# A change to a kernel

A Trainium2 kernel in Tile. Each change is traced through the code before it is run; then its result is given, and at the end why.

## The reference

~~~python
import numpy as np
def setup_inputs():
    B, N = 8, 2176
    return {
        "a": np.random.randn(B, N, N).astype(np.float32),
        "b": np.random.randn(B, N, N).astype(np.float32),
    }
def reference(a, b):
    prod = np.matmul(a, b)
    traces = np.diagonal(prod, axis1=1, axis2=2).sum(axis=-1)
    return traces.astype(np.float32)
import numpy as _np_drawn
_drawn = setup_inputs
def setup_inputs():
    _np_drawn.random.seed(228853995)
    return _drawn()
~~~

## The kernel

This version passes the check below.

~~~python
from contextlib import ExitStack
import concourse.bass as bass
import concourse.tile as tile
from concourse import mybir
from concourse._compat import with_exitstack
class Counted:
    def __init__(self, nc, name):
        self.sem, self.count = nc.alloc_semaphore(name), 0
    def by(self, ins, n=1):
        ins.then_inc(self.sem, n)
        self.count += n
        return self.count
@with_exitstack
def kernel_body(
    ctx: ExitStack,
    tc: tile.TileContext,
    a: bass.AP,
    b: bass.AP,
    out: bass.AP,
):
    nc = tc.nc
    P = 128
    BATCH, N, N2 = a.shape
    assert N == N2 and N % P == 0
    NT = N // P
    SIX, FIVE = 6, 5
    TWICE = 2 * SIX
    assert TWICE + FIVE == NT
    LAST = BATCH - 1
    bf16 = mybir.dt.bfloat16
    f32 = mybir.dt.float32
    MUL, ADD = mybir.AluOpType.mult, mybir.AluOpType.add
    SLOTS = 3
    HALF = 8 * P
    const = ctx.enter_context(tc.tile_pool(name="const", bufs=1))
    big = ctx.enter_context(tc.tile_pool(name="big", bufs=1))
    psum = ctx.enter_context(tc.tile_pool(name="psum", bufs=1, space=bass.MemoryType.PSUM))
    at = big.tile([P, NT, N], bf16, tag="at")
    a_six = big.tile([P, TWICE, N], bf16, tag="a_six")
    b_six = big.tile([P, TWICE, N], bf16, tag="b_six")
    five = big.tile([P, FIVE, N], bf16, tag="five")
    identity32 = const.tile([P, P], f32, tag="identity32")
    identity16 = const.tile([P, P], bf16, tag="identity16")
    ones = const.tile([P, 1], f32, tag="ones")
    sums = const.tile([P, 2 * LAST], f32, tag="sums")
    late = const.tile([P, 8], f32, tag="late")
    diagonal = const.tile([P, P], bf16, tag="diagonal")
    result = const.tile([P, BATCH], f32, tag="result")
    slots = [psum.tile([P, 8, P], f32, tag=f"aT{k}", name=f"aT{k}") for k in range(SLOTS)]
    trace_ps = psum.tile([P, P], f32, tag="trace")
    total = psum.tile([1, 2 * LAST + 1], f32, tag="total")
    groups = [(0, SIX), (SIX * P, SIX), (TWICE * P, FIVE)]
    def tiles_of(rows, start, m):
        words = rows.bitcast(f32)
        dst = at[:, :, start:start + P * m].rearrange("q v (p r) -> q v p r", r=m)
        pairs, singles = [], []
        for first, bm in groups:
            v = first // P
            if bm % 2 == 0:
                for t in range(bm // 2):
                    pairs.append((v + 2 * t, first // 2 + t, bm // 2))
            else:
                singles += [(v + r, first + r, bm) for r in range(bm)]
        for v, c0, step in pairs:
            yield (
                [(f32, r, words[:, r, c0:c0 + step * (P - 1) + 1:step]) for r in range(m)],
                dst[:, v:v + 2, :, :],
                lambda ps: ps[:, 0:m, :].bitcast(bf16).rearrange("q r (p s) -> q s p r", s=2),
            )
        each = 16 // m
        for at0 in range(0, len(singles), each):
            some = singles[at0:at0 + each]
            yield (
                [
                    (bf16, n * m + r, rows[:, r, c0:c0 + step * (P - 1) + 1:step])
                    for n, (_, c0, step) in enumerate(some) for r in range(m)
                ],
                dst[:, some[0][0]:some[0][0] + len(some), :, :],
                lambda ps, k=len(some): ps.bitcast(bf16).rearrange("q a b -> q (a b)")[
                    :, 0:k * m * P
                ].rearrange("q (n r p) -> q n p r", r=m, p=P),
            )
    six_tiles = [
        t for g in range(2)
        for t in tiles_of(a_six[:, g * SIX:(g + 1) * SIX, :], g * SIX * P, SIX)
    ]
    five_tiles = list(tiles_of(five, TWICE * P, FIVE))
    tiles = five_tiles + six_tiles
    EACH, HEAD = len(tiles), len(five_tiles)
    SECOND = HEAD + len(six_tiles) // 2
    on_vector = [n for n in range(EACH) if n % 4 == 3]
    on_scalar = [n for n in range(EACH) if n % 4 != 3]
    def flat(t):
        return t.rearrange("p r k -> p (r k)")
    def six(src):
        return src[0:TWICE * P, :].rearrange("(g p r) k -> p g (r k)", g=2, r=SIX)
    def rows_of(src, start, m, r0, r1):
        return src[start:start + P * m, :].rearrange("(p r) k -> p (r k)", r=m)[:, r0 * N:r1 * N]
    by_twos = "p (g r) k -> p g (r k)"
    def last_b(v):
        if v < TWICE:
            return b_six[:, v, :]
        return five[:, v - TWICE, :]
    class Piece:
        def __init__(self, v0, v1, lo=0, hi=N, parts=((0, P),)):
            self.v0, self.v1, self.lo, self.hi, self.parts = v0, v1, lo, hi, parts
            t, base = (b_six, 0) if v0 < TWICE else (five, TWICE)
            start, m = next((s, m) for s, m in groups if s <= v0 * P < s + m * P)
            r0, r1 = v0 - start // P, v1 - start // P
            assert r1 <= m and (v1 - v0 == 1 or (lo, hi) == (0, N))
            self.dst = flat(t[:, v0 - base:v1 - base, :])[:, lo:hi + (v1 - v0 - 1) * N]
            src = b[LAST, start:start + P * m, :].rearrange("(p r) k -> p (r k)", r=m)
            self.src = src[:, r0 * N + lo:(r1 - 1) * N + hi]
    pieces = [
        Piece(0, 6), Piece(6, 10), Piece(10, 12), Piece(12, 14), Piece(14, 15, parts=((0, 8), (8, 120), (120, P))),
        Piece(15, 16),
        Piece(16, 17, 6 * P, N), Piece(16, 17, 2 * P, 6 * P), Piece(16, 17, 0, 2 * P),
    ]
    shares = [
        (0, N, 0), (0, N, 0), (0, 0, 7), (0, 0, 6), (0, N, 0), (HALF, N, 2),
        (6 * P, 11 * P, 0), (0, 0, 0), (0, 0, 0),
    ]
    words, middle = flat(b_six[:, 0:2, :].bitcast(f32)), N // 2
    nc.scalar.dma_start(out=words, in_=rows_of(a[0], TWICE * P, FIVE, 0, 1))
    nc.scalar.copy(out=five[:, 0, :middle], in_=words[:, :middle])
    nc.vector.tensor_copy(out=five[:, 0, middle:], in_=words[:, middle:])
    with tc.tile_critical(no_gpsimd_drain=True) as section:
        def counted(name):
            return Counted(nc, name)
        d_a6, d_a5, d_b6, d_b5 = (counted(f"load_{x}") for x in ("a6", "a5", "b6", "b5"))
        d_half = [counted(f"half{g}") for g in range(2)]
        d_late = [counted(f"late{n}") for n in range(len(pieces))]
        zeros, ready = counted("zeros"), counted("ready")
        moved, made = nc.alloc_semaphore("moved"), nc.alloc_semaphore("made")
        free = [nc.alloc_semaphore(f"free{k}") for k in range(SLOTS)]
        scalar_done, vector_done = counted("scalar_done"), counted("vector_done")
        product, early, added = counted("product"), counted("early"), counted("added")
        parts, summed, resulted = counted("parts"), counted("summed"), counted("resulted")
        stored, idle = counted("stored"), nc.alloc_semaphore("idle")
        gp = nc.gpsimd
        arrivals = []
        def fetch(count, dst, src, opens=0):
            reached = count.by(gp.dma_start(out=dst, in_=src), 16)
            if opens:
                arrivals.append((count.sem, reached, opens))
        for n in range(BATCH):
            if n == 0:
                fetch(d_a5, flat(five[:, 1:FIVE, :]), rows_of(a[0], TWICE * P, FIVE, 1, FIVE), 1)
            else:
                gp.wait_ge(product.sem, 2 * n - 1)
                fetch(d_a5, flat(five), rows_of(a[n], TWICE * P, FIVE, 0, FIVE), 1)
                gp.wait_ge(made, EACH * n)
            if n < LAST:
                fetch(d_a6, a_six.rearrange(by_twos, g=2), six(a[n]), 2)
            else:
                for g in range(2):
                    fetch(
                        d_half[g], flat(a_six[:, g * SIX:(g + 1) * SIX, :]),
                        rows_of(a[n], g * SIX * P, SIX, 0, SIX), 1,
                    )
            if n == 0:
                tc.wait_critical_data_deps()
                gp.wait_ge(zeros.sem, 2)
                for t in (identity32, identity16):
                    ready.by(gp.affine_select(
                        out=t, in_=t, compare_op=mybir.AluOpType.not_equal, fill=1.0, base=0,
                        pattern=[[-1, P]], channel_multiplier=1,
                    ))
            if n < LAST:
                gp.wait_ge(made, EACH * n + HEAD)
                fetch(d_b5, flat(five), rows_of(b[n], TWICE * P, FIVE, 0, FIVE))
                if n:
                    gp.wait_ge(product.sem, 2 * n)
                fetch(d_b6, b_six.rearrange(by_twos, g=2), six(b[n]))
                continue
            gp.wait_ge(product.sem, 2 * n)
            for k, piece in enumerate(pieces):
                if piece.v0 == TWICE:
                    gp.wait_ge(made, EACH * n + HEAD)
                for p0, p1 in piece.parts:
                    fetch(d_late[k], piece.dst[p0:p1], piece.src[p0:p1])
        for _ in range(20):
            gp.sem_inc(idle)
        gp.drain()
        sp = nc.sync
        for sem, reached, opens in arrivals:
            sp.wait_ge(sem, reached)
            sp.sem_inc(moved, opens)
        pe = nc.tensor
        pe.wait_ge(ready.sem, 3)
        for k in range(SLOTS):
            pe.sem_inc(free[k])
        with pe.Fori(0, BATCH):
            for n, (moves, _, _) in enumerate(tiles):
                if n in (0, HEAD, SECOND):
                    pe.wait_ge(moved, 1).then_inc(moved, -1)
                ps = slots[n % SLOTS]
                pe.wait_ge(free[n % SLOTS], 1).then_inc(free[n % SLOTS], -1)
                for dtype, place, src in moves:
                    if dtype == f32:
                        last = pe.transpose(ps[:, place, :], src, identity32)
                    else:
                        ps16 = ps.bitcast(bf16).rearrange("q a b -> q (a b)")
                        last = pe.transpose(ps16[:, place * P:(place + 1) * P], src, identity16)
                last.then_inc(made, 1)
        pe.wait_ge(product.sem, 2 * LAST)
        early.by(pe.matmul(total[:, 0:2 * LAST], ones, sums, start=True, stop=True))
        pe.wait_ge(scalar_done.sem, BATCH)
        pe.wait_ge(vector_done.sem, BATCH)
        work = []
        for k, (piece, (lo, hi, more)) in enumerate(zip(pieces, shares)):
            mine = []
            for v in range(piece.v0, piece.v1):
                row = last_b(v)
                for c in range(piece.lo, piece.hi, P):
                    if not lo <= c < hi:
                        mine.append((k, at[:, v, c:c + P], row[:, c:c + P]))
            work += mine
            if more:
                x = at[:, piece.v1 - 1, :]
                work += [(k, x[:, 0:P], x[:, 0:4 * P])] * more
        waited, real = -1, [w for w in work if w[2].shape[-1] == P]
        for w in work:
            k, x, y = w
            if k != waited:
                pe.wait_ge(d_late[k].sem, d_late[k].count)
                waited = k
            if y.shape[-1] == P:
                ins = pe.matmul(trace_ps, x, y, start=w is real[0], stop=w is real[-1])
            else:
                pe.matmul(slots[0][:, 0:4, :], x, y, start=True, stop=True)
        added.by(ins)
        act = nc.scalar
        for n in range(BATCH):
            for t in on_scalar:
                _, dst, view = tiles[t]
                if t == on_scalar[0] and n:
                    act.wait_ge(product.sem, 2 * n)
                act.wait_ge(made, EACH * n + t + 1)
                ins = act.copy(out=dst, in_=view(slots[t % SLOTS]))
                if t != on_scalar[-1]:
                    ins.then_inc(free[t % SLOTS], 1)
                else:
                    scalar_done.by(ins)
        dve = nc.vector
        ready.by(dve.memset(ones, 1.0))
        for t in (identity32, identity16):
            zeros.by(dve.memset(t, 0.0))
        def multiply_reduce(x, y, acc, out=None):
            return dve.tensor_tensor_reduce(
                out=x if out is None else out, in0=x, in1=y, scale=1.0, scalar=0.0,
                op0=MUL, op1=ADD, accum_out=acc,
            )
        for n in range(BATCH):
            for t in on_vector:
                _, dst, view = tiles[t]
                if t == on_vector[0] and n:
                    dve.wait_ge(product.sem, 2 * n)
                dve.wait_ge(made, EACH * n + t + 1)
                ins = dve.tensor_copy(out=dst, in_=view(slots[t % SLOTS]))
                if t != on_vector[-1]:
                    ins.then_inc(free[t % SLOTS], 1)
                else:
                    vector_done.by(ins)
            dve.wait_ge(vector_done.sem, n + 1).then_inc(free[on_vector[-1] % SLOTS], 1)
            dve.wait_ge(scalar_done.sem, n + 1).then_inc(free[on_scalar[-1] % SLOTS], 1)
            if n == LAST:
                continue
            for k, (load, t, v0) in enumerate(((d_b5, five, TWICE), (d_b6, b_six, 0))):
                dve.wait_ge(load.sem, 16 * (n + 1))
                product.by(multiply_reduce(
                    flat(at[:, v0:v0 + t.shape[1], :]), flat(t), sums[:, 2 * n + k:2 * n + k + 1],
                ))
        dve.wait_ge(early.sem, 1)
        dve.reduce_sum(
            out=result[:1, 0:LAST],
            in_=total[:, 0:2 * LAST].rearrange("o (b n) -> o b n", n=2),
            axis=mybir.AxisListType.X,
        )
        cols = 0
        for k, (piece, (lo, hi, _)) in enumerate(zip(pieces, shares)):
            if hi > lo:
                dve.wait_ge(d_late[k].sem, d_late[k].count)
                t, base = (b_six, 0) if piece.v0 < TWICE else (five, TWICE)
                if piece.v1 - piece.v0 > 1:
                    x = flat(at[:, piece.v0:piece.v1, :])
                    y = flat(t[:, piece.v0 - base:piece.v1 - base, :])
                else:
                    x, y = at[:, piece.v0, lo:hi], last_b(piece.v0)[:, lo:hi]
                parts.by(multiply_reduce(x, y, late[:, cols:cols + 1]))
                cols += 1
        dve.wait_ge(added.sem, 1)
        parts.by(multiply_reduce(identity32, trace_ps, late[:, cols:cols + 1], out=diagonal))
        cols += 1
        for c in range(cols):
            pe.wait_ge(parts.sem, c + 1)
            ins = pe.matmul(
                total[:, 2 * LAST:], ones, late[:, c:c + 1], start=c == 0, stop=c == cols - 1,
            )
        summed.by(ins)
        dve.wait_ge(summed.sem, 1)
        resulted.by(dve.tensor_copy(out=result[:1, LAST:], in_=total[:, 2 * LAST:]))
        sp.wait_ge(resulted.sem, 1)
        stored.by(sp.dma_start(
            out=out.rearrange("(a b) -> a b", a=1), in_=result[:1, :],
        ), 16)
    landed = sp.to_reg(16)
    awaited = sp.wait_ge(stored.sem, landed).then_inc(stored.sem, 1)
    tc.add_manual_dep(
        awaited.ins, section.name,
        mybir.DependencyInfo(mybir.DependencyClass.NoSync, mybir.DependencyReason.DATA),
    )
_INS = ['a', 'b']
_OUTS = [((8,), 'float32')]
def kernel(**inputs):
    import numpy as _np
    import concourse.bacc as _bacc
    import concourse.tile as _tile
    from concourse import mybir as _mybir
    from concourse.bass_utils import run_bass_kernel_spmd as _run
    nc = _bacc.Bacc("TRN2", target_bir_lowering=False, num_devices=1)
    arrays, args = {}, []
    for name in _INS:
        a = _np.ascontiguousarray(inputs[name])
        if a.dtype.kind in "iu":
            a = a.astype(_np.int64)
        arrays[f"in_{name}_dram"] = a
        args.append(nc.dram_tensor(f"in_{name}_dram", a.shape, _mybir.dt.from_np(a.dtype), kind="ExternalInput").ap())
    for i, (shape, dtype) in enumerate(_OUTS):
        dt = _mybir.dt.from_np(_np.dtype(dtype))
        args.append(nc.dram_tensor(f"out_{i}_dram", shape, dt, kind="ExternalOutput").ap())
    with _tile.TileContext(nc) as tc:
        kernel_body(tc, *args)
    r = _run(nc, [arrays], core_ids=[0])
    got = tuple(r.results[0][f"out_{i}_dram"] for i in range(len(_OUTS)))
    return got[0]
~~~

## The check

Each version is built for the chip and then run in the instruction-level simulator with its race detector on. The run must end, and the outputs must be finite and agree with the reference within bounds. A version can fail by a data race, a semaphore race, a deadlock, NaN or inf, wrong values, a read of memory that it has not written, or a refusal by the build. The simulator fills memory that was never written with NaN and refuses most reads of bytes that still belong to an earlier tile. Tile gives a tile its slot at its first write; tiles of one tag take their slots in the order in which the code first writes them, while other ready work may be reordered; a deadlock over slots is found when the kernel is built.

## Change 1, to the kernel above

~~~diff
--- before.py
+++ after.py
@@ -44,10 +44,11 @@
     ones = const.tile([P, 1], f32, tag="ones")
     sums = const.tile([P, 2 * LAST], f32, tag="sums")
     late = const.tile([P, 8], f32, tag="late")
-    diagonal = const.tile([P, P], bf16, tag="diagonal")
+    diagonals = [const.tile([h, h], bf16, tag=f"diagonal{h}", name=f"diagonal{h}") for h in (P, P // 2)]
     result = const.tile([P, BATCH], f32, tag="result")
     slots = [psum.tile([P, 8, P], f32, tag=f"aT{k}", name=f"aT{k}") for k in range(SLOTS)]
     trace_ps = psum.tile([P, P], f32, tag="trace")
+    near_ps = slots[1][:P // 2, 0, :P // 2]
     total = psum.tile([1, 2 * LAST + 1], f32, tag="total")
     groups = [(0, SIX), (SIX * P, SIX), (TWICE * P, FIVE)]
     def tiles_of(rows, start, m):
@@ -116,9 +117,10 @@
         Piece(15, 16),
         Piece(16, 17, 6 * P, N), Piece(16, 17, 2 * P, 6 * P), Piece(16, 17, 0, 2 * P),
     ]
+    NEAR = len(pieces) - 2
     shares = [
         (0, N, 0), (0, N, 0), (0, 0, 7), (0, 0, 6), (0, N, 0), (HALF, N, 2),
-        (6 * P, 11 * P, 0), (0, 0, 0), (0, 0, 0),
+        (7 * P, 11 * P, 0), (0, 0, 0), (0, 0, 0),
     ]
     words, middle = flat(b_six[:, 0:2, :].bitcast(f32)), N // 2
     nc.scalar.dma_start(out=words, in_=rows_of(a[0], TWICE * P, FIVE, 0, 1))
@@ -134,7 +136,8 @@
         moved, made = nc.alloc_semaphore("moved"), nc.alloc_semaphore("made")
         free = [nc.alloc_semaphore(f"free{k}") for k in range(SLOTS)]
         scalar_done, vector_done = counted("scalar_done"), counted("vector_done")
-        product, early, added = counted("product"), counted("early"), counted("added")
+        product, early = counted("product"), counted("early")
+        added = [counted(f"added{x}") for x in range(2)]
         parts, summed, resulted = counted("parts"), counted("summed"), counted("resulted")
         stored, idle = counted("stored"), nc.alloc_semaphore("idle")
         gp = nc.gpsimd
@@ -209,27 +212,33 @@
         pe.wait_ge(vector_done.sem, BATCH)
         work = []
         for k, (piece, (lo, hi, more)) in enumerate(zip(pieces, shares)):
-            mine = []
+            wide = P if k < NEAR else P // 2
             for v in range(piece.v0, piece.v1):
                 row = last_b(v)
-                for c in range(piece.lo, piece.hi, P):
+                for c in range(piece.lo, piece.hi, wide):
                     if not lo <= c < hi:
-                        mine.append((k, at[:, v, c:c + P], row[:, c:c + P]))
-            work += mine
+                        acc = trace_ps if k < NEAR else near_ps
+                        work.append((k, acc, at[:, v, c:c + wide], row[:, c:c + wide]))
             if more:
                 x = at[:, piece.v1 - 1, :]
-                work += [(k, x[:, 0:P], x[:, 0:4 * P])] * more
-        waited, real = -1, [w for w in work if w[2].shape[-1] == P]
+                work += [(k, None, x[:, 0:P], x[:, 0:4 * P])] * more
+        waited = -1
+        ends = [
+            (next(w for w in work if w[1] is acc), next(w for w in work[::-1] if w[1] is acc))
+            for acc in (trace_ps, near_ps)
+        ]
         for w in work:
-            k, x, y = w
+            k, acc, x, y = w
             if k != waited:
                 pe.wait_ge(d_late[k].sem, d_late[k].count)
                 waited = k
-            if y.shape[-1] == P:
-                ins = pe.matmul(trace_ps, x, y, start=w is real[0], stop=w is real[-1])
-            else:
+            if acc is None:
                 pe.matmul(slots[0][:, 0:4, :], x, y, start=True, stop=True)
-        added.by(ins)
+                continue
+            first, final = ends[k >= NEAR]
+            ins = pe.matmul(acc, x, y, start=w is first, stop=w is final)
+            if w is final:
+                added[k >= NEAR].by(ins)
         act = nc.scalar
         for n in range(BATCH):
             for t in on_scalar:
@@ -289,13 +298,20 @@
                     x, y = at[:, piece.v0, lo:hi], last_b(piece.v0)[:, lo:hi]
                 parts.by(multiply_reduce(x, y, late[:, cols:cols + 1]))
                 cols += 1
-        dve.wait_ge(added.sem, 1)
-        parts.by(multiply_reduce(identity32, trace_ps, late[:, cols:cols + 1], out=diagonal))
-        cols += 1
+        heights = [P] * cols
+        for done, acc, diagonal in zip(added, (trace_ps, near_ps), diagonals):
+            h = acc.shape[0]
+            dve.wait_ge(done.sem, 1)
+            parts.by(multiply_reduce(
+                identity32[:h, :h], acc, late[:h, cols:cols + 1], out=diagonal,
+            ))
+            heights.append(h)
+            cols += 1
         for c in range(cols):
             pe.wait_ge(parts.sem, c + 1)
             ins = pe.matmul(
-                total[:, 2 * LAST:], ones, late[:, c:c + 1], start=c == 0, stop=c == cols - 1,
+                total[:, 2 * LAST:], ones[:heights[c]], late[:heights[c], c:c + 1],
+                start=c == 0, stop=c == cols - 1,
             )
         summed.by(ins)
         dve.wait_ge(summed.sem, 1)
~~~

### Trace

1. The hunks in order:
- `diagonal` becomes two const tiles, bf16 [128,128] and [64,64], with separate tags. `near_ps = slots[1][:P // 2, 0, :P // 2]` is a view of a transpose slot.
- `NEAR = len(pieces) - 2`. Share 6 changes from `(6 * P, 11 * P, 0)` to `(7 * P, 11 * P, 0)`.
- `added` becomes two counters, added0 and added1.
- Work items gain an accumulator. Pieces 7 and 8 use 64-column blocks into `near_ps`. Start and stop come from `ends`.
- The tail reduces two accumulators. `heights` sets the partition count of each final matmul.

2. Tiles and space. Each `tag=f"diagonal{h}"` is distinct (diagonal128, diagonal64), so no slot is shared. SBUF grows by 128 bytes per partition. The big tiles take 73984 + 52224 + 52224 + 21760 = 200192 bytes and the const tiles little over 1 KiB. That leaves roughly 11 KiB below 208 KiB, so growth is not the question. PSUM gains no tile: three slots of two banks, trace and total make eight.

3. `near_ps` is sliced before anything is written to `slots[1]`. Does that bind the wrong bytes? It is a symbolic view of the tile, like `dst = at[:, :, ...]`, which is also built (through `list(tiles_of(...))`) before the critical section. The integer index leaves shape [64,64]: 256 bytes per partition in the first bank of slot 1.

4. Coverage of the last batch. There are 9 pieces, so NEAR is 7. Piece 6 covers row tile 16, columns 6P to 17P. PE takes c = 6P and 11P to 16P; Vector takes 7P to 11P through `at[:, piece.v0, lo:hi]`. Together that is every column once. Piece 7 gives c = 256, 320, ..., 704: eight blocks. Piece 8 gives c = 0, 64, 128, 192: four blocks. Both shares are (0, 0, 0), so `not lo <= c < hi` holds for every block. No column is lost or doubled.

5. Value of a near block. With x and y both [128,64], the product x.T @ y is [64,64], and its diagonal holds the column-wise sums over partitions of at times b. The diagonal sum over twelve blocks is the wanted contribution. The Trainium skill's TensorE page gives the same `lhsT.T @ rhs`. Slices of `at` and `five` are bf16, both starting at partition 0, and the output is fp32 in a single bank: legal operands.

6. Is slot 1 still in use when the near group starts? Tile counts: a six-row group gives 6 pair tiles plus 3 single tiles (five singles, two at a time), so 9. The five-row group gives 6 plus 2, so 8. EACH is 26. Slot 1 is used by n = 1, 4, ..., 22, 25. Tile 25 has 25 % 4 = 1, so ScalarE reads it, and it is `on_scalar[-1]`, counted by `scalar_done.by(ins)`. Tile 23 closes `vector_done`. Vector's slot 1 tiles, 7 and 19, precede it and each was also handed back through `free[1]` before a later transpose of that slot. PE executes `pe.wait_ge(scalar_done.sem, BATCH)` and `pe.wait_ge(vector_done.sem, BATCH)` before building any product. Both thresholds are 8, one increment per batch, so all slot 1 readers are done. The old contents are dead.

7. Accumulation flags. Can the two groups clear each other? Trace owns its own bank, near is in slot 1's first bank, and the filler matmuls write `slots[0][:, 0:4, :]`, one bank of slot 0. The Trainium skill's PSUM page limits the clear by a first matmul to the output's bank and quadrants. Work is ordered by k: trace items for k = 2, 3, 5, 6, then near for k = 7, 8. `ends[0]` is the first item of piece 2 and the c = 16P item of piece 6; `ends[1]` is the c = 256 item and the c = 192 item of piece 8. `w is first` compares tuples built separately, so exactly one match each. Any bits that earlier transposes left under `near_ps` are cleared by near's start. Items with acc None reach `continue` and do not disturb `ends`.

8. Semaphores. added0 receives one increment, on piece 6's last matmul; added1 receives one, on the last near matmul. Vector waits `done.sem` for 1 on each in turn. PE finishes all work before it waits on `parts`, and its work waits only on `d_late`, loaded by gpsimd independent of `added`. No cycle appears.

9. Vector now reads `trace_ps` while PE may be writing `near_ps`. Is that a bank conflict? Trace and slot 1 are separate tiles in separate banks, so the overlap is harmless. After added1 PE writes only `total`, again another bank, so the near read is alone.

10. In-place writes. `multiply_reduce` writes back into x. For piece 6 that is `at[:, 16, 7P:11P]`; PE reads `at[:, 16]` at 6P to 7P, 11P to 17P and 0 to 6P. These are disjoint. The column block that changed owner, 6P to 7P, is no longer written by Vector. Fillers read columns 0 to 4P of tiles 11, 13 and 15, and on tile 15 Vector writes only from 8P.

11. The arrivals. PE waits on `d_late[7]` and `d_late[8]` before the near blocks, and `waited = k` re-waits at each change of k. Vector waits on `d_late[6]` for its narrower part. Each count is final because gpsimd's fetch code precedes both in the trace.

12. The tail. Shares with hi > lo are k = 0, 1, 4, 5, 6, so cols reaches 5. Then two more make 7, within the 8 columns of `late`. `heights` is [128] * 6 + [64]. The near reduction uses `identity32[:64, :64]`, a [64,64] PSUM input, a [64,64] bf16 output and `late[:64, 6:7]`: shapes agree, start partitions are all 0, and only one tensor input is in PSUM. The identity's top-left corner is itself an identity, complete before added1 because PE waited on `ready`.

13. Does anything read `late[64:, 6]`, which nobody writes? The seventh matmul takes `ones[:64]` and `late[:64, 6:7]`, so those bytes stay unread. Its output is still [1,1].

14. A 64-row matmul follows 128-row ones into the same element of `total`. The skill's warning concerns different row tiles of one tiling mode. Here every operand starts at partition 0, and the seventh waits for the seventh `parts` increment. Matmuls complete in program order by the TensorE page. Start is on c = 0, stop on c = 6. `parts` has seven increments, all from Vector in order, with thresholds 1 to 7, so each wait is exact.

15. Weighing. No step left a fault. The riskiest access is the near group in slot 1; it is closed by `pe.wait_ge(scalar_done.sem, BATCH)`. The next riskiest, the half-height column of `late`, is closed by `late[:heights[c], c:c + 1]`. The remaining doubt is a builder rule on mixed row heights. The forecast is a pass.

Verdict before the run: it passes the check (chance of passing: 92 in 100).

### Result

The version passed the check. It also gave the right result on a Trainium2 chip.

## Why change 1 passed

A near version failed with a data race:

~~~text
RaceCondition: Single-core race (core 0)
WRITE(diagonal_73) without proper synchronization with prior op WRITE(diagonal_73) which is DVE instruction #92, but this WRITE is only synchronized with DVE instructions through #80.
Prior Instruction I-1056 : DVE TENSOR_TENSOR_REDUCE wait:S[added0]>=1 out=[dt.bfloat16@diagonal_73_set:[[128, 128], [1, 128]], dt.float32@late_72_set+5:[[8, 128], [1, 1]]] in=[dt.float32@identity32_68_set:[[128, 128], [1, 128]], dt.float32@trace_ps_78_set:[[128, 128], [1, 128]], 0, 1] isa_opcode=174 verify=True op_name=TENSOR_TENSOR_REDUCE rd1_en=True subdim=0 shape=CustomDveShape.TTSS imm2=0.0 row=1 perf_max=0 stateful=False 
[cut]
~~~

From that version to this one:

~~~diff
--- before.py
+++ after.py
@@ -45,5 +45,5 @@
     sums = const.tile([P, 2 * LAST], f32, tag="sums")
     late = const.tile([P, 8], f32, tag="late")
-    diagonal = const.tile([P, P], bf16, tag="diagonal")
+    diagonals = [const.tile([h, h], bf16, tag=f"diagonal{h}", name=f"diagonal{h}") for h in (P, P // 2)]
     result = const.tile([P, BATCH], f32, tag="result")
     slots = [psum.tile([P, 8, P], f32, tag=f"aT{k}", name=f"aT{k}") for k in range(SLOTS)]
@@ -300,9 +300,9 @@
                 cols += 1
         heights = [P] * cols
-        for done, acc in zip(added, (trace_ps, near_ps)):
+        for done, acc, diagonal in zip(added, (trace_ps, near_ps), diagonals):
             h = acc.shape[0]
             dve.wait_ge(done.sem, 1)
             parts.by(multiply_reduce(
-                identity32[:h, :h], acc, late[:h, cols:cols + 1], out=diagonal[:h, :h],
+                identity32[:h, :h], acc, late[:h, cols:cols + 1], out=diagonal,
             ))
             heights.append(h)
~~~

The easiest place to break was the scratch output of the two closing reductions on VectorE. Nothing reads those products, yet both are writes. Each `multiply_reduce` waits only on `done.sem`, which PE raises, and PE raises added1 without waiting for the first reduction: its `parts` waits come after all of `work`. So no wait orders one reduction's completion before the other's write.

This version gives each its own tile: `for h in (P, P // 2)` with distinct tags, and `out=diagonal` taken from `diagonals`. In the near version both wrote one `diagonal`, the second as `diagonal[:h, :h]`, inside the first one's bytes. Its message names I-1056, which waits on added0 and reads `trace_ps`, as the earlier writer of diagonal_73. The later write was synchronized only through DVE #80, short of #92. The later write's own line is cut, but the closing loop is the only writer of `diagonal`, so it is the `near_ps` reduction.

The rule comes from the message: the race detector does not take queue order on VectorE as ordering two overlapping writes. The Trainium skill's VectorE page measures a related read-after-write hazard, not this write-after-write one. The reductions' other outputs do not overlap, because `late[:h, cols:cols + 1]` uses a new column each time. Harm from the near version on a chip: not run.

The trace in hindsight. The forecast was right. Step 2 touched the deciding lines, with "Each `tag=f"diagonal{h}"` is distinct", but used them only for slot space. No step asked whether two VectorE writes without a wait may share scratch, so the hazard the near version met was closed without being named; steps 12 and 14 looked at shapes and at PE's waits. Steps 6, 7 and 9 soundly close the reuse of slot 1. The recount agrees: 26 tiles, 12 near blocks, 7 columns of `late`, 8 PSUM banks. The pass settles step 15's doubt about mixed row heights for the builder and simulator, and the correct chip result supports it there.

To carry over. When a change adds a second VectorE reduction with a throwaway output, check that the output does not overlap the earlier one's unless a wait or an explicit drain orders the two. Queue order did not satisfy the race detector, even for bytes that nothing reads.
